# A change to a kernel

A Trainium2 kernel in Tile. Each change is traced through the code before it is run; then its result is given, and at the end why.

## The inputs

From the reference program:

~~~python
D_MODEL = 1024
BATCH = 1
SEQ = 256
DEPTH = 2
MEM_LEN = 256
N_BRANCHES = 4
MIX_WIDTH = D_MODEL // N_BRANCHES
HEAD_DIM = 64
MIX_HEADS = MIX_WIDTH // HEAD_DIM
NSA_CMP_LEN = 32
NSA_CMP_STRIDE = 16
NSA_SLC_LEN = 64
NSA_TOP_N = 8
NSA_WINDOW = 512
Q_BLOCK = 128
FORCE_BONUS = 1e4
N_BUCKETS = 32
MAX_DISTANCE = 128
RET_CHUNK = 128
ROPE_BASE = 10000.0
RET_NORM_EPS = 1e-5
RWKV_DECAY_LORA = 32
RWKV_AAA_LORA = 32
RWKV_GATE_LORA = 64
RWKV_GN_EPS = 64e-5
RWKV_SIZES = (MIX_WIDTH, MIX_WIDTH, MIX_WIDTH, RWKV_DECAY_LORA, RWKV_AAA_LORA, RWKV_GATE_LORA)
RWKV_COLS = sum(RWKV_SIZES)
CONV_WIDTH = 3
XA_HEADS = 4
XA_HEAD_DIM = D_MODEL // XA_HEADS
D_FF = 4 * D_MODEL
IN_SIZES = (MIX_WIDTH, 6 * HEAD_DIM, 3 * MIX_HEADS, 4 * MIX_WIDTH, RWKV_COLS, 3 * MIX_WIDTH, N_BRANCHES * D_MODEL)
IN_COLS = sum(IN_SIZES)
RMS_EPS = 1e-6
NEG_INF = -1e30
DEPTH_2 = 1
D_MIX = D_MODEL
SB_HEAD_DIM = 64
D_SB = D_MIX // 2
SB_HEADS = D_SB // SB_HEAD_DIM
BLOCK_Q = 128
LRU_BLOCKS = 4
def setup_inputs(seed=0):
    out = dict(first_inputs(seed))
    for name, value in second_inputs(seed + 1).items():
        if name != "x":
            out[name + "_2"] = value
    return out
def setup_inputs(seed=0):
    import zlib
    import numpy as np
    out = dict(_drawn_inputs(seed))
    spreads = {}
    factors = {'nsa_cmp_pe': 4.692,
     'ret_norm_g': 5.121,
     'rwkv_w2': 3.081,
     'rwkv_a0': 2.768,
     'rwkv_k_k': 5.525,
     'rwkv_k_a': 4.495,
     'rwkv_ln_g': 5.468,
     'rwkv_ln_b': 5.367,
     'ln_xa_pre': 2.763,
     'ln_xa_post': 2.814,
     'ln_mlp_pre': 2.766,
     'ln_mlp_post': 2.922,
     'q_norm_g_2': 8.0,
     'k_norm_g_2': 6.375,
     'lru_conv_b_2': 6.573,
     'lru_wa_2': 2.692,
     'lru_ba_2': 22.869,
     'lru_bx_2': 8.0,
     'conf_dw_b_2': 5.305,
     'conf_ln_g_2': 4.628,
     'conf_ln_b_2': 64.0,
     'conf_pw_b_2': 6.47,
     'norm2_g_2': 4.125}
    for name, (base, spread) in spreads.items():
        noise = np.random.default_rng([zlib.crc32(name.encode()), seed]).standard_normal(out[name].shape)
        drawn = base * np.exp(spread * noise) if base else spread * noise
        out[name] = jnp.asarray(drawn.astype(out[name].dtype))
    for name, factor in factors.items():
        out[name] = (out[name] * factor).astype(out[name].dtype)
    return out
~~~

## The kernel

This version passes the check below. Parts that the changes do not touch are left out, as marked.

~~~python
import math
from contextlib import ExitStack, contextmanager
import numpy as np
import concourse.bass as bass
import concourse.tile as tile
from concourse import mybir
F32 = mybir.dt.float32
F32R = mybir.dt.float32r
AF = mybir.ActivationFunctionType
ALU = mybir.AluOpType
AX = mybir.AxisListType
PSUM = bass.MemoryType.PSUM
DRAM = bass.MemoryType.DRAM
P = 128
S = 256
D = 1024
KT = D // P
DEPTH = 2
H = 4
# ... lines 20 to 22 left out
OHW = 384
# ... lines 24 to 66 left out
def _constants():
# ... lines 68 to 102 left out
    row, col = t[:, None], a[None, :]
# ... lines 104 to 140 left out
def _pack(inp):
# ... lines 142 to 176 left out
    def fm(w):
        k, c = w.shape
        return w.reshape(k // P, P, c // P, P).transpose(2, 1, 0, 3).reshape(c // P, P, k // P * P)
    w_in = f["w_in"]
    wb, wg, wbr, wa, wa2 = [], [], [], [], []
    for l in range(DEPTH):
# ... lines 183 to 185 left out
        cols = np.concatenate([rk, w[:, 256:384], cv[:, 256:768], cv[:, 0:256], w[:, 652:1164],
                               w[:, 0:256], w[:, 384:448], w[:, 512:576]], axis=1)
        wb.append(fm(cols))
        g = fm(w[:, 3340:]).reshape(4, 8, P, 1024)
        br = np.stack([fm(f["w_branch"][l, m]) for m in range(4)])
        wg.append(g)
        wbr.append(br.reshape(4, 2, 4, P, 256).transpose(0, 1, 3, 2, 4).reshape(4, 2, P, 1024))
        vg = w[:, 1164:1676]
        wa.append(vg.reshape(4, 2, P, 512).transpose(0, 2, 1, 3).reshape(4, P, 1024))
        a2 = np.concatenate([w[:, 448:512], w[:, 576:640], w[:, 640:652]], axis=1)
        wa2.append(a2.reshape(2, 4, P, 140).transpose(0, 2, 1, 3).reshape(2, P, 560))
    out["win_b"] = np.stack(wb)
    out["win_g"] = np.stack(wg)
    out["w_br"] = np.stack(wbr)
    out["win_a"] = np.stack(wa)
    out["win_a2"] = np.stack(wa2)
    out["wq_b"] = np.stack([fm(f["xa_wq"][l]) for l in range(DEPTH)])
    out["wk_b"] = np.stack([fm(f["xa_wkv"][l][:, :D]) for l in range(DEPTH)])
# ... lines 204 to 210 stand in the diff
    out["cmpw"] = cw.reshape(DEPTH, P, 2 * 16 * 64)
    out["pe"] = f["nsa_cmp_pe"].reshape(DEPTH, 16, 2, 64).transpose(0, 2, 3, 1).reshape(DEPTH, P, 16)
    out["lora"] = np.concatenate([f["rwkv_w2"], f["rwkv_a2"], f["rwkv_g2"]], axis=1)
    out["posts"] = np.stack([f["ln_mix_post"], f["ln_xa_post"], f["ln_mlp_post"]], axis=1)
    out["rel_bias"] = f["rel_bias"]
    w2 = f["w_in_2"][0]
    out["w2_b"] = fm(w2[:, 1536:])
    out["w2_a"] = w2[:, :1536]
    bd = np.zeros((2, P, 2, P), np.float32)
    for n, nm in enumerate(("lru_wa_2", "lru_wx_2")):
# ... lines 221 to 225 left out
    out["rows2"] = np.concatenate([f["conf_ln_g_2"], f["conf_ln_b_2"], f["conf_pw_b_2"]], axis=1)[0]
# ... lines 227 to 233 left out
    rt = np.concatenate([f["router_coarse_2"][0], f["router_fine_2"][0]], axis=1)
    out["router"] = rt.reshape(8, P, 36).transpose(1, 0, 2).reshape(P, 288)
    out["eu"] = np.stack([f[nm][0].reshape(32, 4, 2, P, 512) for nm in ("exp_w_gate_2", "exp_w_up_2")], 2).transpose(
# ... lines 237 to 241 left out
class KB:
    def __init__(self, ctx, tc, A, out, dbg=None):
        self.ctx = ctx
        self.scope = 1
        self.tc, self.nc, self.A, self.out = tc, tc.nc, A, out
# ... lines 247 to 252 stand in the diff
        self.rawi = 0
        tp = lambda name, bufs, **k: ctx.enter_context(tc.tile_pool(name=name, bufs=bufs, **k))
        self.cp = tp("cp", 1)
# ... lines 256 to 258 left out
    def nm(self, s):
        self.uid += 1
        return f"{s}_{self.uid}"
# ... lines 262 to 268 left out
    def hT(self):
        return [self.hp.tile([P, 2048], F32R, tag="hT", name=self.nm("hT" + q), bufs=2) for q in "hl"]
    def fm(self, name, dt=F32):
        return self.fp.tile([P, 2048], dt, tag="fm", name=self.nm(name))
# ... lines 273 to 276 left out
    def t(self, name, n, dt=F32, bufs=2):
        if n <= 64:
            return self.tp_.tile([P, n], dt, tag=name, name=self.nm(name), bufs=bufs)
        if name[0] == "o" and name[1].isdigit():
            c = "oo"
        else:
            c = {"r_": "r", "ns": "n", "xa": "n", "gt": "g"}.get(name[:2], "m") + ("1" if n <= 256 else "2" if n <= 518 else "4")
# ... lines 284 to 288 left out
        return self.tp_.tile([P, w], dt, tag=c, name=self.nm(name), bufs=b)[:, :n]
    def ps(self, pool="A", name="ps"):
        if self.scope == 1 and pool == "A":
            pool = "RRRC"[self.acc % 4]
            self.acc += 1
        return self.psp[pool].tile(
            [P, 512], F32, tag="ps" + pool, name=self.nm(name))
    def V(self, name, i=0, n=1):
        o = VEC[name] + i
        return self.vec[:, o:o + n]
# ... lines 299 to 301 left out
    def load_cst(self, k, pool):
        t = pool.tile([P, _nc[k]], F32, tag="cst" + k, name="cst_" + k, bufs=1)
        self.nc.scalar.dma_start(t, self.A["cst_" + k])
        self.cst[k] = t
    def raw(self, src, n):
        if self.scope == 2:
            i = self.rawi
            self.rawi += 1
            if i % 2 == 0:
                self.half = self.wp.tile([P, 2048], F32, tag="raw", name=self.nm("raw"), bufs=NRAW2)
            t = self.half[:, i % 2 * 1024:(i % 2 + 1) * 1024]
            dst = t[:, :n]
            if len(src.shape) == 3:
                dst = dst.rearrange("p (a b) -> p a b", a=src.shape[1])
            self.nc.sync.dma_start(dst, src)
            return t
        i = self.rawi
        self.rawi = (i + 1) % sum(n for _, _, n in self.raws)
        for pool, tag, n_ in self.raws:
            if i < n_:
                break
            i -= n_
        t = pool.tile([P, 1024], F32, tag=tag, name=self.nm("raw"), bufs=n_)
        dst = t[:, :n]
        if len(src.shape) == 3:
            dst = dst.rearrange("p (a b) -> p a b", a=src.shape[1])
        self.nc.sync.dma_start(dst, src)
        return t
    def split(self, raw, n, home=None):
        if home:
            t = self.fm("late", F32R) if home == "f" else self.tp_.tile([P, 2048], F32R, tag="late", name=self.nm("late"),
                                                                        bufs=NLATE)
            hi, lo = t[:, 0:1024], t[:, 1024:]
        else:
            hi = self.hp.tile([P, 1024], F32R, tag="whi", name=self.nm("whi"))
            lo = self.hp.tile([P, 1024], F32R, tag="wlo", name=self.nm("wlo"))
        self.nc.scalar.activation(hi[:, :n], raw[:, :n], AF.Copy)
        self.nc.vector.tensor_tensor(lo[:, :n], raw[:, :n], hi[:, :n].bitcast(F32), op=ALU.subtract)
        return hi, lo
    def weights(self, src, n, home=None):
        return self.split(self.raw(src, n), n, home)
    def mm(self, out, lhsT, rhs, start, stop, **k):
        return self.nc.tensor.matmul(out, lhsT, rhs, start=start, stop=stop, **k)
# ... lines 345 to 353 left out
    def dense_a(self, outs, w, x, k, first, last, tiles=(0, 1)):
        wh, wl = w
        xh, xl = x
        for t in tiles:
            sh = xh[:, k * S + t * P: k * S + t * P + P]
            sl = xl[:, k * S + t * P: k * S + t * P + P]
            for (o, wo, n) in outs[t]:
                self.mm(o, sh, wh[:, wo:wo + n], first, False)
                self.mm(o, sh, wl[:, wo:wo + n], False, False)
            for (o, wo, n) in outs[t]:
                self.mm(o, sl, wh[:, wo:wo + n], False, last)
    def dense_a1024(self, src_k, x, nk, name, homes=(None,) * LATE):
        ps = [[self.ps("A", name) for _ in range(2)] for _ in range(2)]
# ... lines 367 to 379 left out
    def rsqrt(self, out, in_, n, scale, eps):
        self.nc.vector.tensor_scalar(out, in_, scale, eps, op0=ALU.mult, op1=ALU.add)
        self.nc.gpsimd.tensor_tensor(out, out, self.C("nhalf")[:, :n], op=ALU.pow)
    def to_fm(self, xn, gain, name, T=None):
        T = T or self.hT()
# ... lines 385 to 390 left out
        ps = self.ps(pool, name)
        for kk in range(2):
# ... lines 393 to 395 left out
        for kk in range(2):
# ... lines 397 to 403 left out
    def sumsq(self, x, ss, n):
        return self.sumsq_ps(x[:, n * 512:(n + 1) * 512], ss, n)
# ... lines 406 to 413 left out
    def prenorm(self, x, gain, name, sq=None, T=None):
        if sq is None:
            xn = self.fm(name + "n").rearrange("p (t d) -> p t d", t=2)
            xn = [xn[:, t] for t in range(2)]
        else:
            xn = [self.tp_.tile([P, D], F32, tag="xn", name=self.nm("xn"), bufs=2) for _ in range(2)]
        return self.to_fm(self.scaled(x, xn, sq), gain, name, T)
    def scaled(self, x, xn, sq=None):
        nc = self.nc
        xs = []
        for t in range(2):
            dst = xn[t]
            if sq is None:
                ss = self.cp.tile([P, 2], F32, tag="xsq", name=self.nm("xsq"), bufs=4)
                for n in range(2):
                    self.sumsq(x[t], ss, n)
            else:
                ss = sq[t]
# ... lines 432 to 441 left out
    def postnorm(self, ps, row, x):
        nc = self.nc
        sq = [self.cp.tile([P, 2], F32, tag="xsq", name=self.nm("xsq"), bufs=4) for _ in range(2)]
        self.last = None
        for t in range(2):
            ss = self.cp.tile([P, 2], F32, tag="po_ss", name=self.nm("po_ss"), bufs=4)
            g = []
            for n in range(2):
                i1 = self.sumsq_ps(ps[t][n], ss, n)
                gn = self.hp.tile([P, 512], F32, tag="pj", name=self.nm("pj"), bufs=2)
                i2 = nc.vector.tensor_tensor(gn, ps[t][n], row[:, n * 512:(n + 1) * 512], op=ALU.mult)
                g.append(gn)
            if t:
                self.last = i1.ins, i2.ins
                with self.behind():
                    self.sumsq(x[0], sq[0], 1)
            r = self.rstd(ss)
            for n in range(2):
                xv = x[t][:, n * 512:(n + 1) * 512]
                nc.vector.scalar_tensor_tensor(xv, g[n], r, xv, op0=ALU.mult, op1=ALU.add)
                if n == 0 or t:
                    self.sumsq(x[t], sq[t], n)
        return sq
    def post_a(self, ps, row):
        ss = self.cp.tile([P, 2], F32, tag="po_ss", name=self.nm("po_ss"), bufs=4)
        g = []
        for n in range(2):
            self.sumsq_ps(ps[n], ss, n)
            gn = self.hp.tile([P, 512], F32, tag="pj", name=self.nm("pj"), bufs=2)
            self.nc.vector.tensor_tensor(gn, ps[n], row[:, n * 512:(n + 1) * 512], op=ALU.mult)
            g.append(gn)
        return ss, g
    def post_b(self, x, ss, g):
        sq = self.cp.tile([P, 2], F32, tag="xsq", name=self.nm("xsq"), bufs=4)
        r = self.rstd(ss)
        for n in range(2):
            xv = x[:, n * 512:(n + 1) * 512]
            self.nc.vector.scalar_tensor_tensor(xv, g[n], r, xv, op0=ALU.mult, op1=ALU.add)
            self.sumsq(x, sq, n)
# ... lines 481 to 490 stand in the diff
        ps = self.ps("C", "xT")
        for k in range(4):
            m = self.nc.tensor.transpose(ps[:, k * P:(k + 1) * P], xn[:, n * 512 + k * P:n * 512 + (k + 1) * P],
# ... lines 494 to 499 left out
        self.last = i1.ins, i2.ins
    def turnover(self, ps, row, x, gain, ws):
        T = self.hT()
        z = [self.ps("B", "first") for _ in range(2)]
        def unit(t, qs):
            for q in qs:
                for kk in range(2):
                    k = 2 * q + kk
                    (wh, wl), (sh, sl) = ws[q], (y[:, k * S + t * P:k * S + t * P + P] for y in T)
                    wc = slice(kk * 512, (kk + 1) * 512)
# ... lines 510 to 522 stand in the diff
        unit(1, range(4))
        return T, z
    @contextmanager
    def behind(self, on=True):
        if on:
            with self.tc.issue_after(self.last[0]), self.tc.issue_after(self.last[1]):
                yield
        else:
            yield
    def row(self, src, name):
        t = self.tp_.tile([P, D], F32, tag=name, name=self.nm(name))
        self.nc.sync.dma_start(t, src.unsqueeze(0).to_broadcast([P, D]))
        return t
    def bcast_row(self, src, n, name, bufs=1):
        t = self.t(name, n, bufs=bufs)
        self.nc.sync.dma_start(t, src.unsqueeze(0).to_broadcast([P, n]))
        return t
    def psum_scope(self, st, **pools):
        for k, n in pools.items():
            self.psp[k] = st.enter_context(self.tc.tile_pool(name="ps" + k, bufs=n, space=PSUM))
    def setup(self):
# ... lines 544 to 554 stand in the diff
        self.c8 = self.cp.tile([P, 2], F32, tag="c8", name="c8")
        tmp = self.t("lamt", 2)
        lam = self.V("lru_lam", 0, 2)
        nc.scalar.activation(tmp, lam, AF.Abs)
# ... lines 559 to 568 left out
        nc.vector.tensor_copy(hm(rbx)[:32], rb[:32, :].unsqueeze(2).to_broadcast([32, 4, P]))
# ... lines 570 to 574 left out
        scr = self.dp.tile([H, P, OHW], F32, tag="bscr", name="bscr")
        for h in range(H):
            ps = self.ps("C", "bias")
            self.mm(ps[:, :OHW], hm(rbh)[:33, h, :], ohr[:33, :], True, False)
            self.mm(ps[:, :OHW], hm(rbl)[:33, h, :], ohr[:33, :], False, True)
# ... lines 580 to 588 stand in the diff
    def head_stats(self, src, n, eps, name):
        nc = self.nc
        mu = self.t(name + "hs_mu", 8, bufs=2)
        nc.vector.tensor_reduce(mu, src, axis=AX.X, op=ALU.add)
# ... lines 593 to 595 left out
        nc.vector.tensor_tensor(d3, src, mu.unsqueeze(2).to_broadcast([P, 8, 64]), op=ALU.subtract)
        sq = self.t(name + "hs_sq", 512, bufs=1)
        nc.scalar.activation(sq, d, AF.Square)
        var = self.t(name + "hs_v", 8, bufs=2)
        nc.vector.tensor_reduce(var, sq.rearrange("p (g e) -> p g e", g=8), axis=AX.X, op=ALU.add)
        self.rsqrt(var, var, 8, 1.0 / 64, eps)
        nc.vector.tensor_tensor(d3, d3, var.unsqueeze(2).to_broadcast([P, 8, 64]), op=ALU.mult)
# ... lines 603 to 608 left out
        nc.vector.tensor_tensor(lo, ps, hi.bitcast(F32), op=ALU.subtract)
        return hi, lo
    def to_o(self, y, name):
        ps = self.ps("C", name)
# ... lines 613 to 617 left out
    def b_tiles(self, l, hT, idx, pool="B"):
        ps = None
        for n, i in enumerate(idx):
            with self.behind(idx[0] == 6 and 0 < n < 4):
                w = self.weights(self.A["win_b"][l, i], 1024)
# ... lines 623 to 626 left out
            yield i, v
    def rwkv_in(self, l, hT):
        nc = self.nc
        Z = self.fm("rz")
# ... lines 631 to 635 left out
    def rwkv(self, l):
        nc, A = self.nc, self.A
        tt, stt, ts = nc.vector.tensor_tensor, nc.vector.scalar_tensor_tensor, nc.vector.tensor_scalar
        act = nc.scalar.activation
        Z3 = self.rw_z
        Dt = self.fm("rd")
        M = Dt[:, :7 * S].rearrange("p (j s) -> p j s", j=7)
        order = (6, 2, 3, 0, 1, 4, 5)
        for j in order:
            tt(M[:, j], Z3[:, j, 0:S], Z3[:, j, 1:], op=ALU.subtract)
            stt(M[:, j], M[:, j], self.V(f"mu{l}", j), Z3[:, j, 1:], op0=ALU.mult, op1=ALU.add)
        r, k, v, lo = M[:, 0:2], M[:, 2:4], M[:, 4:6], M[:, 6]
        lw = self.t("r_loraw", 256)
        nc.sync.dma_start(lw, A["lora"][l])
        LT = self.t("r_lorat", 256)
        act(LT[0:32], lo[0:32], AF.Tanh)
# ... lines 652 to 659 stand in the diff
            js = slice(j * S, (j + 1) * S)
            self.mm(pw[:, js], lw[0:32, j * P:(j + 1) * P], LT[0:32], True, True)
            act(sw[:, js], pw[:, js], AF.Tanh, scale=0.5, bias=hb[:, j:j + 1])
            self.mm(pa[:, js], lw[32:64, j * P:(j + 1) * P], lo[32:64], True, True)
            act(a[:, js], pa[:, js], AF.Tanh, scale=0.5, bias=hb[:, 2 + j:3 + j])
        ts(sw, sw, -0.5 * EXPM, -0.5 * EXPM, op0=ALU.mult, op1=ALU.add)
        ts(a, a, 0.5, 0.5, op0=ALU.mult, op1=ALU.add)
        c = self.t("r_cc", 512)
        for j in range(2):
            js = slice(j * S, (j + 1) * S)
# ... lines 670 to 675 left out
        kk, sq = self.t("r_kk", 512), self.t("r_sq", 512)
        for j in range(2):
            js = slice(j * S, (j + 1) * S)
            act(kk[:, js], k[:, j], AF.Copy, scale=self.V(f"k_k{l}", j))
        act(sq, kk, AF.Square)
        pn = self.ps("R", "pn")
# ... lines 682 to 686 left out
        ts(rn, pn[:, 0:8], 1e-24, None, op0=ALU.max)
# ... lines 688 to 690 left out
        pr = self.ps("R", "pr")
# ... lines 692 to 695 left out
        tt(kk, kk, pr, op=ALU.mult)
# ... lines 697 to 711 left out
        tt(Bt, kk, a, op=ALU.mult)
# ... lines 713 to 719 left out
        pb = self.ps("R", "pb")
# ... lines 721 to 728 left out
            ps = self.ps("R", "tm" + name)
# ... lines 730 to 748 left out
            ps = self.ps("R", nm)
# ... lines 750 to 758 left out
        for i in range(2):
# ... lines 760 to 762 left out
            pgs = [self.ps("R", "g") for _ in range(2)]
# ... lines 764 to 787 left out
            N, X = self.t("r_n", 256), self.t("r_x", 256)
# ... lines 789 to 828 left out
                ps = self.ps("R", "tat")
# ... lines 830 to 835 left out
        pg = self.ps("R", "pg")
# ... lines 837 to 840 left out
        g8 = lambda x: x.rearrange("p (g e) -> p g e", g=8)
# ... lines 842 to 851 left out
                pu = [self.ps("R", "pu")[:, :256].rearrange("p (w j s) -> p w j s", w=2, j=2) for _ in range(2)]
# ... lines 853 to 864 left out
                pS = self.ps("R", "pS")
# ... lines 866 to 880 left out
        py = self.ps("R", "py")
# ... lines 882 to 890 left out
        tt(ys, ys, py, op=ALU.add)
# ... lines 892 to 896 left out
        ps = self.to_o(yn, "o2")
# ... lines 898 to 907 left out
    def conv(self, l, hT):
# ... lines 909 to 913 left out
        Y = self.t("cv_y", 512)
# ... lines 915 to 933 left out
    def a_proj(self, l, hT, ps=None):
        nc = self.nc
        if ps is None:
            ps = [self.ps("C", "vg") for _ in range(2)]
            for q in range(4):
                w = self.weights(self.A["win_a"][l, q], 1024)
                for kk in range(2):
                    k = 2 * q + kk
                    self.dense_a([[(ps[t], kk * 512, 512)] for t in range(2)], w, hT, k, k == 0, k == 7)
        vr, gr = self.t("rt_v", 512), self.t("rt_g", 512)
        for t in range(2):
            nc.scalar.activation(vr[:, t * S:(t + 1) * S], ps[t][:, :S], AF.Copy)
            nc.vector.tensor_copy(gr[:, t * S:(t + 1) * S], ps[t][:, S:])
        return vr, gr
    def a_small(self, l, hT):
        nc = self.nc
        ps = self.ps("B", "va2")
        ws = [self.weights(self.A["win_a2"][l, q], 560) for q in range(2)]
# ... lines 952 to 965 left out
    def retention(self, l, hT, vr, gr):
        nc = self.nc
        tt = nc.vector.tensor_tensor
        R = self.t("rt_r", 1024)
        for i, v in self.b_tiles(l, hT, range(14, 18)):
# ... lines 971 to 974 left out
            if n % 2:
# ... lines 976 to 978 left out
                ws = slice((n - 1) * S, (n + 1) * S)
# ... lines 980 to 1008 left out
        nc.scalar.activation(sg, gr, AF.Tanh, scale=0.5)
        nc.vector.scalar_tensor_tensor(sg, sg, 1.0, gr, op0=ALU.add, op1=ALU.mult)
        nc.vector.scalar_tensor_tensor(yn, yn, 0.5, sg, op0=ALU.mult, op1=ALU.mult)
        self.dump(f"ret{l}", yn)
        ps = self.to_o(yn, "o1")
# ... lines 1014 to 1021 left out
    def nsa_in(self, l, hT):
        nc, A = self.nc, self.A
        tt, ts = nc.vector.tensor_tensor, nc.vector.tensor_scalar
# ... lines 1025 to 1030 left out
        kk = self.t("ns_kk", 512)
# ... lines 1032 to 1049 left out
    def nsa(self, l, z, vsw):
        nc, A = self.nc, self.A
        tt, ts = nc.vector.tensor_tensor, nc.vector.tensor_scalar
        act = nc.scalar.activation
        cw, pe, kc, vc, kk, q = z
# ... lines 1055 to 1059 left out
        X = self.t("ns_xx", 512)
# ... lines 1061 to 1085 left out
        ts(gt, gt, 0.5, 0.5, op0=ALU.mult, op1=ALU.add)
        po = self.ps("C", "nso")
        o4 = po.rearrange("p (j t) -> p j t", j=2)
        for i in range(2):
# ... lines 1090 to 1097 left out
            st = boff + 31
# ... lines 1099 to 1171 left out
    def merge(self, l, m, hT, o, merged, first, pools="B"):
        nc = self.nc
        for dt in range(8):
            if dt % 4 == 0:
                wbr = self.weights(self.A["w_br"][l, m, dt // 4], 1024)
            w = self.weights(self.A["win_g"][l, m, dt], 1024)
# ... lines 1178 to 1180 left out
            T = self.t("gt_T", 256, bufs=3)
            nc.scalar.activation(T, ps[:, 0:S], AF.Tanh, scale=0.5)
            md = merged[:, dt * S:(dt + 1) * S]
            if first:
# ... lines 1185 to 1188 left out
    def split_fm(self, src, name, scale=1.0, nt=8):
        nc = self.nc
        hi, lo = self.fm(name + "h", F32R), self.fm(name + "l", F32R)
        for k in range(nt):
            s = slice(k * S, (k + 1) * S)
            nc.scalar.activation(hi[:, s], src[:, s], AF.Copy, scale=scale)
            nc.vector.scalar_tensor_tensor(lo[:, s], src[:, s], scale, hi[:, s].bitcast(F32),
# ... lines 1196 to 1218 stand in the diff
        self.merge(l, 1, hT, o1, merged, False, "BR")
        o2 = self.rwkv_out(l, *y2)
        self.merge(l, 2, hT, o2, merged, False, "BR")
# ... lines 1222 to 1224 left out
    def mix_out(self, l, mT):
        row = self.bcast_row(self.A["posts"][l, 0], D, "post", bufs=2)
        ps = self.dense_a1024(lambda k: self.A["w_mix_out"][l, k * P:(k + 1) * P, :], mT, KT, "mo")
        self.xsq = self.postnorm(ps, row, self.x)
        self.dump_x(f"xmix{l}")
    def mem(self):
        mem = self.fm("mem")
# ... lines 1232 to 1234 left out
    def kv(self, l, mT):
        nc, A = self.nc, self.A
        K = self.fm("K")
        for f in range(8):
            w = self.weights(A["wk_b"][l, f], 1024)
# ... lines 1240 to 1242 left out
        ps = self.dense_a1024(lambda k: A["wv_a"][l, k * P:(k + 1) * P, :], mT, KT, "vproj")
        V = self.fm("V")
        for t in range(2):
            for n in range(2):
                nc.scalar.activation(V[:, t * D + n * 512:t * D + (n + 1) * 512], ps[t][n], AF.Copy)
        return K, V
    def xo(self):
        return [self.tp_.tile([P, 2048], F32R, tag="xo", name=self.nm("xo" + q), bufs=4) for q in "hl"]
    def xattn(self, l, K, V):
        nc, A = self.nc, self.A
        act = nc.scalar.activation
        hT = self.prenorm(self.x, f"ln_xa_pre{l}", "xh", self.xsq, self.xo())
# ... lines 1255 to 1284 left out
        def values(h, pT):
# ... lines 1286 to 1309 left out
        row, gain = self.row(A["posts"][l, 1], "post"), self.row(A["pres"][2 * l], "gain")
        ps = self.dense_a1024(lambda k: A["xa_wo"][l, k * P:(k + 1) * P, :], (oh, ol), KT, "wo", "fffft")
        ws = [self.weights(A["w1_a"][l, q], 1024) for q in range(4)]
        return self.turnover(ps, row, self.x, gain, ws)
    def mlp(self, l, hT, z):
        nc, A = self.nc, self.A
        act = nc.scalar.activation
        stt = nc.vector.scalar_tensor_tensor
        row = self.row(A["posts"][l, 2], "post")
        gain = self.row(A["pres"][1 + 2 * l], "gain")
        acc = [[self.ps("A", "w2") for _ in range(2)] for _ in range(2)]
        h4 = self.fm("h4", F32R)
        h4h, h4l = (h4[:, n * 1024:(n + 1) * 1024].rearrange("p (f t s) -> p f t s", f=4, t=2) for n in range(2))
        def first(ps):
# ... lines 1324 to 1334 left out
        def up(f):
# ... lines 1336 to 1345 left out
            self.hidden = i1.ins, i2.ins
# ... lines 1347 to 1350 left out
        def down(f, h):
            n = f - 32 + len(homes)
            w = self.weights(A["mlp_w2"][l, f * P:(f + 1) * P, :], 1024, homes[n] if n >= 0 else None)
            if n < 0:
                self.dense_a(outs, w, h, 0, f == 0, False)
            else:
                late.append((f, w, h))
        s0, s1 = first(z[0]), first(z[1])
# ... lines 1359 to 1367 left out
        for t in range(2):
            for f, w, h in late:
                self.dense_a(outs, w, h, 0, False, f == 31, (t,))
        with self.tc.issue_after(self.hidden[0]), self.tc.issue_after(self.hidden[1]):
            ws = [self.sb_weights(0, q) if l else self.weights(A["win_a"][1, q], 1024) for q in range(4)]
        return self.turnover(acc, row, self.x, gain, ws)
# ... lines 1374 to 1380 stand in the diff
        ss = self.t("sb_ss", 16)
        g8 = lambda x: x.rearrange("p (g e) -> p g e", g=8)
# ... lines 1383 to 1393 stand in the diff
            nc.vector.tensor_scalar(gain, self.V("q_norm"), 0.125, None, op0=ALU.mult)
        T = self.t("qkT", 1024)
        for jp in range(2):
            ps = self.ps("C", "sbT")
            for jj in range(2):
                for t in range(2):
                    o = (2 * g + t) * 512 + (2 * jp + jj) * P
# ... lines 1401 to 1426 stand in the diff
            qh, kh = qT[bb, j * S:(j + 1) * S], kT[bb, j * S:(j + 1) * S]
            pz = self.ps("C", "sbz")
            self.mm(pz[:, 0:S], kh[:, 0:P], qh, True, True)
            self.mm(pz[:, S:S + P], kh[:, P:S], qh[:, P:S], True, True)
            zz = pz[:, 0:384]
            e, lk, z = self.t("sb_e", 384), self.t("sb_lk", 384), self.t("sb_z", 384)
            act(e, zz, AF.Abs)
            act(e, e, AF.Exp, scale=-1.0)
            act(e, e, AF.Ln, bias=1.0)
            stt(lk, zz, 0.0, e, op0=ALU.max, op1=ALU.add)
            tt(lk, lk, self.C("mneg"), op=ALU.mult)
            stt(z, zz, 0.0, e, op0=ALU.min, op1=ALU.subtract)
            z3 = z.rearrange("p (g s) -> p g s", g=3)
            nc.gpsimd.tensor_tensor(z3[:, 0:3:2], z3[:, 0:3:2], self.C("amask").unsqueeze(1).to_broadcast([P, 2, P]),
                                    op=ALU.add)
            px = self.ps("A", "sbx")
            self.warm(px[:, 384:512])
            self.mm(px[:, 0:S], self.C("sufx"), lk[:, 0:S], True, False)
            self.mm(px[:, P:S], self.C("ones"), lk[:, S:S + P], False, True)
# ... lines 1446 to 1456 stand in the diff
        for n, i in enumerate(idx):
            with self.behind(idx[0] == 4 and n in (1, 2, 3)):
                w = self.weights(self.A["w2_b"][i], 1024)
# ... lines 1460 to 1463 left out
            step()
            yield i, v
# ... lines 1466 to 1468 left out
    def lru_in(self, hT, step):
        act = self.nc.scalar.activation
        X = self.t("lr_x", 518)
        x3 = X.rearrange("p (j s) -> p j s", j=2)
        self.nc.gpsimd.memset(x3[:, :, 0:3], 0.0)
        G = self.t("lr_g", 512)
        for i, v in self.w2_tiles(hT, range(0, 4), step):
# ... lines 1476 to 1480 left out
    def lru(self, x3, G, ynorm):
        nc, A = self.nc, self.A
        tt, stt, ts = nc.vector.tensor_tensor, nc.vector.scalar_tensor_tensor, nc.vector.tensor_scalar
# ... lines 1484 to 1486 left out
        ts(Q, Q, 0.044715, 1.0, op0=ALU.mult, op1=ALU.add)
# ... lines 1488 to 1493 left out
        hb = self.t("lr_hb", 4)
# ... lines 1495 to 1497 left out
        R, I = self.t("lr_r", 512), self.t("lr_i", 512)
# ... lines 1499 to 1511 left out
        T = self.t("lr_t", 512)
# ... lines 1513 to 1525 left out
        ps = self.ps("B", "lrT")
# ... lines 1527 to 1535 left out
        nc, A = self.nc, self.A
# ... lines 1537 to 1542 left out
        for i, v in self.w2_tiles(hT, range(4, 8), pool="A"):
# ... lines 1544 to 1556 left out
        ps = self.ps("B", "dw")
# ... lines 1558 to 1571 left out
    def conf_tail(self, Y, ynorm):
        nc, A = self.nc, self.A
        tt, stt, ts = nc.vector.tensor_tensor, nc.vector.scalar_tensor_tensor, nc.vector.tensor_scalar
# ... lines 1575 to 1579 left out
        ps = self.ps("B", "cfT")
# ... lines 1581 to 1584 left out
        st = self.t("cf_st", 4)
# ... lines 1586 to 1591 left out
        sq = self.t("cf_q", 512)
# ... lines 1593 to 1600 left out
        act(sq, d, AF.Exp, scale=-1.0)
        act(sq, sq, AF.Ln, bias=1.0)
        act(sq, sq, AF.Exp, scale=-1.0)
        tt(d, d, sq, op=ALU.mult)
        yield
        ps = self.ps("B", "cfU")
# ... lines 1607 to 1612 left out
        ps = self.ps("B", "cfp")
# ... lines 1614 to 1619 left out
        yield
        for t in range(2):
            ynorm(t, y[:, t * S:(t + 1) * S], 768, 256)
    def dense2_in(self, hT, first):
        nc, A = self.nc, self.A
        act = nc.scalar.activation
        qkn, yn = self.fm("qkn"), self.fm("yn")
        xs = [yn[:, 0:D], yn[:, D:]]
        def ynorm(t, src, o, w):
            ss = self.t("y_ss", 1, bufs=6)
            act(xs[t][:, o:o + w], src, AF.Square, scale=float(w) ** -0.5, accum_out=ss)
            self.rsqrt(ss, ss, 1, 1.0, 1e-6)
            nc.vector.tensor_scalar(xs[t][:, o:o + w], src, ss, None, op0=ALU.mult)
        u3 = self.conformer_in(hT)
        q = self.sb_heads(0, first, qkn)
        Y = self.t("cf_y", 512)
        conv = self.conf_conv(u3, Y)
        nc.sync.dma_start(self.router, A["router"])
        x3, G = self.lru_in(hT, lambda: next(conv, None))
        lru = self.lru(x3, G, ynorm)
# ... lines 1640 to 1651 stand in the diff
            pre = nc.scalar.preload_act_table_set("natural_log_exp_and_others")
        wo = lambda k: self.weights(A["w_out"][k * P:(k + 1) * P, :], 1024)
        held = []
        def side():
            tail = self.conf_tail(Y, ynorm)
            for n in range(8):
                next(tail, None)
                if n in EARLY:
# ... lines 1660 to 1666 stand in the diff
        po = [[self.ps("B", "wout") for _ in range(2)], None]
        outs = lambda: [[(po[t][n], n * 512, 512) for n in range(2)] if po[t] else None for t in range(2)]
        for k in (4, 5, 6, 7):
            if k - 4 >= len(held):
                held.append((k, wo(k)))
            self.dense_a(outs(), held[k - 4][1], yT, k, k == 4, False, (0,))
        for t in range(2):
            ynorm(t, ya[t], 0, 512)
        for kp in (0, 1):
            self.to_fm_part(yT, xs, "out_norm", "yT", kp, "C")
        po[1] = [self.ps("A", "wout") for _ in range(2)]
        for k, w in held:
            self.dense_a(outs(), w, yT, k, k == 4, False, (1,))
        held = [(k, wo(k)) for k in (0, 1, 2, 3)]
        r3 = self.router.rearrange("p (k c) -> p k c", k=KT)
        nc.vector.tensor_tensor(r3, r3, self.V("norm2", 0, KT).unsqueeze(2).to_broadcast([P, KT, 36]), op=ALU.mult)
        keep = self.tc.keep_in_program_order
        hT2 = [self.t("hT2", 1024) for _ in range(2)]
        self.xsq = [self.cp.tile([P, 2], F32, tag="xsq", name=self.nm("xsq"), bufs=4) for _ in range(2)]
        self.L = self.cp.tile([P, 72], F32, tag="r_L", name="r_L", bufs=1)
        self.xh, self.xl = self.fm("xh", F32R), self.fm("xl", F32R)
        self.rs = [None, None]
        pl = []
        def out_half(t, n, ks):
            for k in ks:
                w = held[k][1]
# ... lines 1693 to 1707 left out
                pl.append(self.ps("A", "logits"))
# ... lines 1709 to 1752 left out
        nc.vector.tensor_reduce(m, v, axis=AX.X, op=ALU.min)
        nc.vector.tensor_tensor(out, v, m.unsqueeze(2).to_broadcast([P, 2, n]), op=ALU.is_equal)
    def m(self, name, n, dt=F32, bufs=1):
        return self.tp_.tile([P, n], dt, tag="m_" + name, name=self.nm(name), bufs=bufs)
    def route(self):
        nc, A = self.nc, self.A
        tt, ts = nc.vector.tensor_tensor, nc.vector.tensor_scalar
# ... lines 1760 to 1771 left out
        nc.vector.tensor_reduce(mx, lc, axis=AX.X, op=ALU.max)
# ... lines 1773 to 1781 left out
        nc.vector.tensor_reduce(m1, sl, axis=AX.X, op=ALU.max)
# ... lines 1783 to 1786 left out
        nc.vector.tensor_reduce(m2, sl, axis=AX.X, op=ALU.max)
# ... lines 1788 to 1840 left out
        t = pool.tile([P, 2048], F32, tag=tag, name=self.nm("raw"), bufs=n)
# ... lines 1842 to 1859 left out
    def experts(self, x=None):
        nc, A = self.nc, self.A
        tt, stt = nc.vector.tensor_tensor, nc.vector.scalar_tensor_tensor
        act = nc.scalar.activation
        y = [[self.ps("A", "y") for _ in range(2)] for _ in range(2)]
# ... lines 1865 to 1917 left out
        def gated(ps):
            T = self.m("GU", 512)
# ... lines 1920 to 1956 left out
        for p in range(17):
            last = p == 16
            if not last:
                if p % 2 == 0:
                    X = nX
# ... lines 1962 to 1967 left out
            if not last:
# ... lines 1969 to 1974 left out
                T = gated(ps)
# ... lines 1976 to 2006 left out
    def layer(self, l, pool, pre):
# ... lines 2008 to 2011 left out
        with ExitStack() as st:
            self.tp_ = pool(st, f"xat{l}")
            K, V = self.kv(l, memT)
# ... lines 2015 to 2018 left out
    def run(self):
        tc = self.tc
        dense = ExitStack()
        self.hp = dense.enter_context(tc.tile_pool(name="hp", bufs=4))
        with ExitStack() as st:
# ... lines 2024 to 2029 left out
            pool = lambda st, name: st.enter_context(tc.tile_pool(name=name, bufs=1, reuse_waits="tile"))
# ... lines 2031 to 2034 left out
    def second(self, dense, pre, moe=True):
        tc = self.tc
        with ExitStack() as st:
            pool = lambda name, bufs=1, s=st, **k: s.enter_context(
                tc.tile_pool(name=name, bufs=bufs, reuse_waits="tile", **k))
# ... lines 2040 to 2077 left out
~~~

## The check

Each version is built for the chip and then run in the instruction-level simulator with its race detector on. The run must end, and the outputs must be finite and agree with the reference within bounds. A version can fail by a data race, a semaphore race, a deadlock, NaN or inf, wrong values, a read of memory that it has not written, or a refusal by the build. The simulator fills memory that was never written with NaN and refuses most reads of bytes that still belong to an earlier tile. Tile gives a tile its slot at its first write; tiles of one tag take their slots in the order in which the code first writes them, while other ready work may be reordered; a deadlock over slots is found when the kernel is built. The race detector takes semaphore waits and drains, with what follows from them, as order. Queue order serves between TensorE's matmuls and transposes, except in the row-tile case below; on another engine it does not order a compute instruction's write after an earlier compute instruction's read, whatever the distance. It also counts as data races, when nothing orders them, two engines on one PSUM bank and 32-partition quadrant, reads included; two matmuls from different row tiles of one tiling mode into one bank and quadrant; and two Pool instructions in which different Q7 cores both read or both write the same 16 partitions, the cores being counted from each operand's start partition. A wait on an engine's compute instruction covers its earlier compute instructions. Most reads of SBUF or PSUM bytes last written under another tensor's name are refused, padding included.

## Change 1, to the kernel above

~~~diff
--- before.py
+++ after.py
@@ -204,7 +204,7 @@
     out["wv_a"] = f["xa_wkv"][:, :, D:]
     out["w1_b"] = np.stack([fm(f["mlp_w1"][l][:, 512:]) for l in range(DEPTH)])
     out["w1_a"] = f["mlp_w1"][:, :, :512].reshape(DEPTH, 4, 2, P, 512).transpose(0, 1, 3, 2, 4).reshape(DEPTH, 4, P, 1024)
-    out["pres"] = np.stack([f["ln_mlp_pre"][0], f["ln_mix_pre"][1], f["ln_mlp_pre"][1], f["norm1_g_2"][0]])
+    out["pres"] = np.stack([f["ln_mlp_pre"][0], f["ln_mix_pre"][1], f["ln_mlp_pre"][1], f["norm1_g_2"][0], f["ln_mix_pre"][0]])
     for n in ("w_mix_out", "xa_wo", "mlp_w2"):
         out[n] = f[n]
     cw = f["nsa_cmp_w"].reshape(DEPTH, 2, 16, 2, 64, 64).transpose(0, 3, 4, 2, 1, 5)
@@ -247,6 +247,7 @@
         self.dbg = dbg or {}
         self.uid = 0
         self.xsq = self.last = None
+        self.fresh = False
         self.acc = 0
         self.moe_ = 0
         self.cst = {}
@@ -481,10 +482,15 @@
         return sq
     def pre_a(self, x, sq, gain):
         r = self.rstd(sq)
-        xn = self.tp_.tile([P, D], F32, tag="xn", name=self.nm("xn"), bufs=2)
+        if self.fresh:
+            xn = self.fm("xn")
+        else:
+            xn = self.tp_.tile([P, D], F32, tag="xn", name=self.nm("xn"), bufs=2)
         for n in range(2):
             ns = slice(n * 512, (n + 1) * 512)
-            self.nc.vector.scalar_tensor_tensor(xn[:, ns], x[:, ns], r, gain[:, ns], op0=ALU.mult, op1=ALU.mult)
+            m = self.nc.vector.scalar_tensor_tensor(xn[:, ns], x[:, ns], r, gain[n] if self.fresh else gain[:, ns],
+                                                    op0=ALU.mult, op1=ALU.mult)
+        self.normed = m.ins
         return xn
     def pre_b(self, xn, T, t, n, keep):
         hi, lo = (y.rearrange("p (k t s) -> p k t s", k=KT, t=2)[:, 4 * n:4 * n + 4, t] for y in T)
@@ -510,13 +516,23 @@
                     for a, b in ((sh, wh), (sh, wl), (sl, wh)):
                         m = self.mm(z[t], a, b[:, wc], a is sh and b is wh and k == 0, a is sl and k == KT - 1)
                         self.tc.keep_in_program_order(m)
-        a0 = self.post_a(ps[0], row)
-        xn = self.pre_a(x[0], self.post_b(x[0], *a0), gain)
-        a1 = self.post_a(ps[1], row)
+        def tile(t, a):
+            if a:
+                return self.pre_a(x[t], self.post_b(x[t], *a), gain)
+            sq = self.cp.tile([P, 2], F32, tag="xsq", name=self.nm("xsq"), bufs=4)
+            for n in range(2):
+                self.sumsq(x[t], sq, n)
+            return self.pre_a(x[t], sq, gain)
+        a0 = ps and self.post_a(ps[0], row)
+        xn = tile(0, a0)
+        if self.fresh:
+            with self.tc.issue_after(self.normed):
+                ws = ws()
+        a1 = ps and self.post_a(ps[1], row)
         for n in range(2):
             self.pre_b(xn, T, 0, n, n)
         unit(0, (0, 1, 2))
-        xn = self.pre_a(x[1], self.post_b(x[1], *a1), gain)
+        xn = tile(1, a1)
         self.pre_b(xn, T, 1, 0, True)
         unit(0, (3,))
         self.pre_b(xn, T, 1, 1, True)
@@ -544,11 +560,21 @@
         nc, A = self.nc, self.A
         x = self.xp.tile([P, 2 * D], F32, tag="x", name="x")
         self.x = [x[:, t * D:(t + 1) * D] for t in range(2)]
-        for t in range(2):
-            nc.sync.dma_start(self.x[t], A["x"][t * P:(t + 1) * P, :])
+        grow = self.hp.tile([P, D], F32, tag="whi", name="grow")
+        self.load_cst("a", self.cp)
+        nc.scalar.dma_start(grow[0:1, :], A["pres"][4].unsqueeze(0))
         self.vec = self.cp.tile([P, NV], F32, tag="vec", name="vec")
         nc.scalar.dma_start(self.vec, A["vec"])
-        self.load_cst("a", self.cp)
+        nc.sync.dma_start(self.x[0], A["x"][0:P, :])
+        self.raw0 = self.raw(A["win_a"][0, 0], 1024)
+        nc.sync.dma_start(self.x[1], A["x"][P:S, :])
+        one = self.hp.tile([P, 1024], F32, tag="wlo", name="one")[:, 0:512]
+        nc.vector.memset(one, 1.0)
+        self.gain0 = [self.ps("R", "gain") for _ in range(2)]
+        for _ in range(2):
+            self.mm(self.gain0[1], one[:, 0:P], one, True, True)
+        for n in range(2):
+            self.mm(self.gain0[n], one[0:1, 0:P], grow[0:1, n * 512:(n + 1) * 512], True, True)
     def setup_late(self):
         nc, A = self.nc, self.A
         self.load_cst("b", self.kp)
@@ -580,9 +606,12 @@
             bs = self.t("bsb", OHW, bufs=2)
             nc.vector.tensor_copy(bs, ps[:, :OHW])
             nc.scalar.dma_start(scr[h], bs)
+        self.scr = scr
+    def load_bias(self):
+        nc = self.nc
         self.bias = self.kp.tile([P, H, S], F32, tag="bias", name="bias")
         for h in range(H):
-            fl = scr[h].rearrange("p j -> (p j)")
+            fl = self.scr[h].rearrange("p j -> (p j)")
             skew = bass.AP(tensor=fl.tensor, offset=fl.offset + 127, ap=[[OHW - 1, P], [1, S]])
             nc.scalar.dma_start(self.bias[:, h, :], skew)
         self.dump("bias", self.bias)
@@ -652,8 +681,9 @@
         act(LT[64:128], lo[64:128], AF.Tanh, scale=0.5)
         ts(LT[64:128], LT[64:128], 0.5, 0.5, op0=ALU.mult, op1=ALU.add)
         hb = self.t("hb", 4)
-        ts(hb[:, 0:2], self.V(f"w0{l}", 0, 2), 0.5, None, op0=ALU.mult)
-        ts(hb[:, 2:4], self.V(f"a0{l}", 0, 2), 0.5, None, op0=ALU.mult)
+        with self.behind():
+            ts(hb[:, 0:2], self.V(f"w0{l}", 0, 2), 0.5, None, op0=ALU.mult)
+            ts(hb[:, 2:4], self.V(f"a0{l}", 0, 2), 0.5, None, op0=ALU.mult)
         pw, pa = self.ps("R", "pw"), self.ps("R", "pa")
         sw, a = self.t("r_c", 512), self.t("r_a", 512)
         for j in range(2):
@@ -1196,23 +1226,25 @@
                                            op0=ALU.mult, op1=ALU.subtract)
         return hi, lo
     def mix(self, l, hT=None, first=None):
-        if first is None:
-            hT = self.prenorm(self.x, f"ln_mix_pre{l}", "h", self.xsq)
-        else:
-            vr, gr = self.a_proj(l, hT, first)
+        if l == 0:
+            self.fresh = True
+            ws = lambda: [self.split(self.raw0, 1024)] + [self.weights(self.A["win_a"][0, q], 1024) for q in (1, 2, 3)]
+            hT, first = self.turnover(None, None, self.x, self.gain0, ws)
+            self.fresh = False
+        vr, gr = self.a_proj(l, hT, first)
         self.rwkv_in(l, hT)
         if l == 0:
             with self.behind():
                 self.setup_late()
         z = self.nsa_in(l, hT)
         vsw = self.a_small(l, hT)
+        if l == 0:
+            self.load_bias()
         y2 = self.rwkv(l)
         o0 = self.nsa(l, z, vsw)
         o3 = self.conv(l, hT)
         merged = self.fm("merged")
         self.merge(l, 3, hT, o3, merged, True)
-        if first is None:
-            vr, gr = self.a_proj(l, hT)
         o1 = self.retention(l, hT, vr, gr)
         mem = self.mem()
         self.merge(l, 0, hT, o0, merged, False)
@@ -1374,7 +1406,7 @@
     def sb_weights(self, g, c):
         src = self.A["w2_a"][2 * c * P:(2 * c + 2) * P, g * 512:(g + 1) * 512].rearrange("(k p) c -> p k c", p=P)
         return self.weights(src, 1024)
-    def sb_heads(self, g, ps, qkn):
+    def sb_heads(self, g, ps, qkn, between=lambda: None):
         nc = self.nc
         tt = nc.vector.tensor_tensor
         act = nc.scalar.activation
@@ -1383,11 +1415,13 @@
         for t in range(2):
             sq = self.t("sb_sq", 512)
             act(sq, ps[t], AF.Square)
-            nc.vector.tensor_reduce(ss[:, 8 * t:8 * t + 8], g8(sq), axis=AX.X, op=ALU.add)
-        self.rsqrt(ss, ss, 16, 1.0 / 64, 1e-6)
+            st = ss[:, 8 * t:8 * t + 8]
+            nc.vector.tensor_reduce(st, g8(sq), axis=AX.X, op=ALU.add)
+            self.rsqrt(st, st, 8, 1.0 / 64, 1e-6)
         for t in range(2):
             dst = qkn[:, (2 * g + t) * 512:(2 * g + t + 1) * 512]
             tt(g8(dst), g8(ps[t]), ss[:, 8 * t:8 * t + 8].unsqueeze(2).to_broadcast([P, 8, 64]), op=ALU.mult)
+        between()
         gain = self.V("k_norm")
         if g == 0:
             gain = self.t("qg", 1)
@@ -1401,26 +1435,44 @@
                     nc.tensor.transpose(ps[:, jj * S + t * P:jj * S + t * P + P], qkn[:, o:o + P], self.C("ident"))
             act(T[:, jp * 512:(jp + 1) * 512], ps, AF.Copy, scale=gain)
         return T
-    def sb_kv(self, hT, step, qkn):
+    def sb_chunk(self, w, c, hT, ps):
+        for kk in range(2):
+            k = 2 * c + kk
+            self.dense_a([[(ps[t], kk * 512, 512)] for t in range(2)], w, hT, k, k == 0, k == 7)
+    def sb_keys(self, hT, step, qkn):
+        ps = [self.ps("A", "qkv") for _ in range(2)]
+        ws = [self.sb_weights(1, c) for c in range(4)]
+        for t in range(2):
+            for c in range(4):
+                for kk in range(2):
+                    self.dense_a([[(p, kk * 512, 512)] for p in ps], ws[c], hT, 2 * c + kk, c + kk == 0, c + kk == 4, (t,))
+                step()
+                if c % 2:
+                    step()
+        ws = [self.sb_weights(2, 0)]
         V2 = self.t("v2", 1024)
-        for g in (1, 2):
-            ps = [self.ps("A", "qkv") for _ in range(2)]
-            for c in range(4):
-                w = self.sb_weights(g, c)
-                for kk in range(2):
-                    k = 2 * c + kk
-                    self.dense_a([[(ps[t], kk * 512, 512)] for t in range(2)], w, hT, k, k == 0, k == 7)
-                    step()
-            if g == 1:
-                kT = self.sb_heads(1, ps, qkn)
-        for t in range(2):
-            self.nc.scalar.activation(V2[:, t * 512:(t + 1) * 512], ps[t], AF.Copy)
-        return kT, V2
-    def sb_attention(self, qT, kT, V2, side):
+        values = self.sb_values(hT, V2, ws)
+        return self.sb_heads(1, ps, qkn, lambda: next(values)), V2, values
+    def sb_values(self, hT, V2, ws):
+        ps = [self.ps("A", "qkv") for _ in range(2)]
+        for c in range(4):
+            self.sb_chunk(ws[c] if c < 1 else self.sb_weights(2, c), c, hT, ps)
+            if c == 3:
+                for t in range(2):
+                    self.nc.scalar.activation(V2[:, t * 512:(t + 1) * 512], ps[t], AF.Copy)
+            yield
+    def sb_attention(self, qT, kT, side):
         nc = self.nc
         tt, stt = nc.vector.tensor_tensor, nc.vector.scalar_tensor_tensor
         act = nc.scalar.activation
-        yb = [self.ps("A", "sby") for _ in range(2)]
+        kT, V2, values = kT
+        yb, held = None, []
+        def summed(h, z):
+            vs = slice(h * 64, h * 64 + 64)
+            v1 = slice(512 + h * 64, 512 + h * 64 + 64)
+            self.mm(yb[0][:, vs], z[:, 0:P], V2[:, vs], True, True)
+            self.mm(yb[1][:, vs], z[:, P:S], V2[:, vs], True, False)
+            self.mm(yb[1][:, vs], z[:, S:S + P], V2[:, v1], False, True)
         for h in range(8):
             j, b = divmod(h, 2)
             bb = slice(64 * b, 64 * b + 64)
@@ -1446,11 +1498,14 @@
             self.mm(px[:, S:S + P], self.C("sufx"), lk[:, S:S + P], True, True)
             tt(z, z, px[:, 0:384], op=ALU.add)
             act(z, z, AF.Exp)
-            vs = slice(h * 64, h * 64 + 64)
-            v1 = slice(512 + h * 64, 512 + h * 64 + 64)
-            self.mm(yb[0][:, vs], z[:, 0:P], V2[:, vs], True, True)
-            self.mm(yb[1][:, vs], z[:, P:S], V2[:, vs], True, False)
-            self.mm(yb[1][:, vs], z[:, S:S + P], V2[:, v1], False, True)
+            held.append((h, z))
+            next(values, None)
+            if h:
+                if yb is None:
+                    yb = [self.ps("A", "sby") for _ in range(2)]
+                for q in held:
+                    summed(*q)
+                held = []
             next(side, None)
         return yb
     def w2_tiles(self, hT, idx, step=lambda: None, pool="B"):
@@ -1640,12 +1695,12 @@
         def step():
             next(lru, None)
             next(conv, None)
-        k, v = self.sb_kv(hT, step, qkn)
+        k = self.sb_keys(hT, step, qkn)
         for g in (lru, conv):
             for _ in g:
                 pass
-        return q, k, v, Y, xs, ynorm
-    def dense2_out(self, q, k, v, Y, xs, ynorm):
+        return q, k, Y, xs, ynorm
+    def dense2_out(self, q, k, Y, xs, ynorm):
         nc, A = self.nc, self.A
         act = nc.scalar.activation
         with self.tc.issue_after(self.last_tanh.ins):
@@ -1660,7 +1715,7 @@
                     held.append((4 + len(held), wo(4 + len(held))))
                 yield
         with self.tc.issue_after(pre.ins):
-            ya = self.sb_attention(q, k, v, side())
+            ya = self.sb_attention(q, k, side())
         yT = self.hT()
         for kp in (2, 3):
             self.to_fm_part(yT, xs, "out_norm", "yT", kp, "B")
~~~

### Trace

1. Hunks in order.
   - `pres` gains a fifth row.
   - `self.fresh` flag.
   - `pre_a`: `xn` from tag `fm`, gain as two halves, `self.normed`.
   - `turnover`: local `tile`, `ps` may be None, `ws` callable.
   - `setup`: `grow` (tag `whi`), `one` (tag `wlo`), reordered DMAs, `raw0`, `gain0` in PSUM pool R.
   - `setup_late` split; `load_bias` reads `self.scr`.
   - `rwkv`: `hb` placed under `behind()`.
   - `mix`: layer 0 goes through `turnover`; `a_proj` always gets `first`.
   - `sb_heads`: rsqrt per half, `between`.
   - `sb_kv` becomes `sb_chunk`, `sb_keys`, `sb_values`; `V2` [P,1024], PSUM tag `psA`.
   - `sb_attention`: delayed `summed`, `held`, late `yb`.
   - `dense2_in`, `dense2_out`: tuple plumbing.

2. `pres`: stacked entries 0 to 3 keep their index, and the new one is 4. Users read `pres[2*l]` and `pres[1+2*l]`, at most 3, and setup reads `pres[4]`. The row has 1024 values and `grow[0:1, :]` is [1,1024]. Indices agree.

3. Is every byte of `grow` and `one` that is read also written? `grow` gets partition 0 only by DMA, and the matmul reads `grow[0:1, n*512:(n+1)*512]`, inside that row. `one` is a view of columns 0:512, filled by memset on 128 partitions; the matmuls read `one[:, 0:P]`, `one` and `one[0:1, 0:P]`. The product over K=1 is 1.0 times the gain, written to all 128 partitions of the bank. The two earlier full matmuls into `gain0[1]` write 512 columns and are overwritten by a starting matmul. All are on TensorE at row 0, in queue order. This closes.

4. Is the gain legal on VectorE? `scalar_tensor_tensor(xn, x, r, gain[n])` has x in SBUF, r as an SBUF [P,1] scalar and one PSUM tensor. The Trainium skill (PSUM page) allows at most one tensor input from PSUM. One is the count, so it is legal.

5. `turnover` with `ps=None`: `a0 = ps and ...` gives None, and `tile(0, None)` allocates `xsq`, runs two `sumsq` calls, and `pre_a` writes both halves of `xn[:, 0:1024]`. `pre_b` reads columns n*512 to n*512+511, at most 1023, inside the written half of the 2048-wide `fm` tile. `self.normed` is set in `pre_a` before `issue_after(self.normed)`. For fresh=False, `ws` stays a list. `unit` reads `ws` as a closure variable after its reassignment. The `ws` list has four pairs, `raw0` first, and `raw0` is loaded with `win_a[0,0]`, chunk 0. Correct.

6. `load_bias` runs after `setup_late` (called in `mix` for l == 0) and before `nsa`. `self.scr` holds the DRAM tile, all four heads written. The read uses the same tile under the same name. In `rwkv`, `self.last` was set by the layer's turnover. These close.

7. `sb_heads`: `st` is an 8-column slice; rsqrt takes 8 constants and 1/64. The numbers match the old 16-wide form.

8. `sb_keys` flags: start is `c + kk == 0`, only (0,0). Stop is `c + kk == 4`; c ≤ 3 and kk ≤ 1, so only (3,1), k=7. `outs` has two entries and tiles is `(t,)`. Four weight pairs are live against `hp` bufs=4. Both passes complete in order t=0, then t=1. Correct.

9. Who writes `V2`, and when? The only writer is in `sb_values`: `if c == 3: ... activation(V2[:, t*512:(t+1)*512], ps[t], AF.Copy)`. The generator does one chunk per `next`. Count the advances:
   - `sb_heads(1, ps, qkn, lambda: next(values))` calls `between()` once: c=0, then yield.
   - attention h=0: `held.append`, `next(values, None)`: c=1. `if h:` is false.
   - h=1: `next(values, None)`: c=2, yield. `if h:` is true, `yb` is allocated, and `summed(0, z)`, `summed(1, z)` are issued.
   - h=2: `next(values, None)`: c=3, and `V2` is written here.

10. Could another line advance `values` earlier? `dense2_in` passes the triple on as `k`; its `step` advances `lru` and `conv` only. `dense2_out` passes `k` to `sb_attention` and `side()` works on `conf_tail` and `wo`. The first `sb_heads` call, g=0, uses the default `between` that does nothing. No printed line gives the missing advance, so at h=1 only chunks 0, 1, 2 have been traced.

11. Consequence. `summed(0, z)` traces `self.mm(yb[0][:, vs], z[:, 0:P], V2[:, vs], True, True)` with vs = 0:64, while `V2` has no write before it. Dependencies follow traced accesses: the later activation becomes a write after this read, so it cannot move ahead of it. The tile has no slot either, since a slot comes at first write. The read meets bytes that were never written under that name. This does not depend on schedule. From h=2 on, `V2` is written and `held` has one entry per head, so only heads 0 and 1 are hit.

12. Remaining places. The values accumulators complete at h=2, and their last chunk needs nothing from `px`, so PSUM A pressure shows no certain cycle; the pool size is in left-out lines. `z` for two heads is held; its buffer count is also left out.

13. Weighing: the setup, turnover and key paths close. The read of `V2` at h=1, one generator step before its writer, is certain on every schedule. The forecast is a failure by a read of unwritten memory, whether flagged as the tile is traced or as NaN-filled bytes read; a slot cycle from the same misplaced read is the lesser alternative.

Verdict before the run: it reads memory that it has not written, or goes out of bounds (chance of passing: 3 in 100).

### Result

The version read memory that it had not written, or went out of bounds.

~~~text
RuntimeError: Attempt to read data for sbuf tensor v2_2253_13540 (id: 1794) accessed memory that's potentially conflicting with
  - late_2143_12790 (line 273, 
~~~

## Trying a fix

Steps 9 and 11 found this. `v2_2253_13540`, id 1794, is the unwritten `V2`; line 273 is `fm`'s tile call, behind `late_2143_12790`; the message is cut there. One more advance must precede head 1; `between` supplies it without holding a third `z`.

~~~diff
--- before.py
+++ after.py
@@ -1453,5 +1453,5 @@
         V2 = self.t("v2", 1024)
         values = self.sb_values(hT, V2, ws)
-        return self.sb_heads(1, ps, qkn, lambda: next(values)), V2, values
+        return self.sb_heads(1, ps, qkn, lambda: (next(values), next(values))), V2, values
     def sb_values(self, hT, V2, ws):
         ps = [self.ps("A", "qkv") for _ in range(2)]
~~~

Chunks 0 and 1 now go in `between`, 2 at head 0 and 3 at head 1, where both halves of `V2` are written before `yb` and `summed`. The extra `sb_weights` pair comes earlier, after the key pairs are used, and the value banks stay two. The slot counts for shared tags and PSUM A are left out, which limits confidence. Chance of passing: 77 in 100.

The patched version passed the check.

The run confirms that `V2` is written before `summed` reads it at head 1, and that the slots and banks left open in the forecast sufficed; the patched version was not run on a chip. The patch cures the fault and adds no explicit order. It gives up tracing one value chunk inside the attention loop, since chunk 1 now precedes the key transposes. No hunk of the change was proven alone.

## Why change 1 failed

The rule that decides the case comes from the description of the check: most reads of SBUF or PSUM bytes last written under another tensor's name are refused, and the message shows that this one was.

Before the change, `sb_kv` traced all four value chunks and both copies into `V2` before it returned, so `sb_attention` could not meet an unfilled `V2`.

On a chip the matmuls of heads 0 and 1 would multiply by stale bytes instead of values, by the code's own order, so the outputs would be wrong. Not run.

The trace in hindsight. The forecast was right, by the true cause. Steps 9 to 11 decided it, and their count of the advances holds.

The result settles the alternative left in step 13: the run ended at the refused read, not in a slot cycle. Step 12 rested on left-out lines for the PSUM pool size and the buffer count of `z`. The patched version still holds two `z` tiles at head 1 and passes, so neither stood in the way there.

To carry over. When a producer becomes a generator advanced by its consumer's loop, count every `next` up to the first read and confirm that the chunk which writes the shared tile has already run.
